# A change to a kernel

A Trainium2 kernel in raw Bass. Each change is traced through the code before it is run; then its result is given, and at the end why.

## The inputs

From the reference program:

~~~python
D_MODEL = 1024
BATCH = 1
SEQ = 512
DEPTH = 1
N_META = 16
GRID_W = 64
NA_WIN_ROWS = 8
NA_WIN_COLS = 16
NA_HEADS = 8
NA_HEAD_DIM = 64
NA_WIDTH = NA_HEADS * NA_HEAD_DIM
GLA_HEADS = 4
GLA_DK = 64
GLA_DV = 128
GLA_KW = GLA_HEADS * GLA_DK
GLA_VW = GLA_HEADS * GLA_DV
GLA_GATE_RANK = 16
GLA_GATE_TAU = 16.0
GLA_CHUNK = 64
MIX_WIDTH = NA_WIDTH + GLA_VW
IN_COLS = 3 * NA_WIDTH + 2 * GLA_KW + 2 * GLA_VW + 2 * GLA_GATE_RANK
D_FF = 2816
CONV_W = 3
RMS_EPS = 1e-6
N_HEADS = 8
HEAD_DIM = 64
ATTN_WIDTH = N_HEADS * HEAD_DIM
IDX_HEADS = 8
IDX_DIM = 64
TOPK_MAX = 256
Q_BLOCK = 128
CONV_CH = 512
CONV_WIDTH = 31
D_FF_2 = -(-8 * D_MODEL // (3 * 256)) * 256
N_MOD = 6
EPS = 1e-6
_drawn_inputs = setup_inputs
def setup_inputs(seed=0):
    out = dict(first_inputs(seed))
    for name, value in second_inputs(seed + 1).items():
        if name != "x":
            out[name + "_2"] = value
    return out
def setup_inputs(seed=0):
    import zlib
    import numpy as np
    out = dict(_drawn_inputs(seed))
    spreads = {}
    factors = {'ffn_conv_b': 3.201,
     'norm_mix_g_2': 8.0,
     'b_dw_2': 23.913,
     'conv_ln_g_2': 37.753,
     'conv_ln_b_2': 39.032,
     'norm_ffn_g_2': 8.0,
     'b_ada_2': 4.335,
     'norm_final_g_2': 7.697}
    for name, (base, spread) in spreads.items():
        noise = np.random.default_rng([zlib.crc32(name.encode()), seed]).standard_normal(out[name].shape)
        drawn = base * np.exp(spread * noise) if base else spread * noise
        out[name] = __import__('jax').numpy.asarray(drawn.astype(out[name].dtype))
    for name, factor in factors.items():
        out[name] = (out[name] * factor).astype(out[name].dtype)
    return out
~~~

## The kernel

This version passes the check below. Parts that the changes do not touch are left out, as marked.

~~~python
import numpy as np
import concourse.bass as bass
from concourse import mybir
from contextlib import ExitStack
F32 = mybir.dt.float32
F32R = mybir.dt.float32r
I32 = mybir.dt.int32
ALU = mybir.AluOpType
ACT = mybir.ActivationFunctionType
AX = mybir.AxisListType
P = 128
D = 1024
KD = D // P
SEQ = 512
META = 16
T = META + SEQ
EPS = 1e-6
GRID_W, GRID_R = 64, 8
NA_H, DH = 8, 64
GLA_H, DK, DV, CHUNK = 4, 64, 128, 64
NCHUNK = SEQ // CHUNK + 1
RANK = 16
ZW = 2 * RANK
DFF = 2816
JF = DFF // P
CONVF = 3
CONV_CH, CONV_W = 512, 31
NMOD = 6
UROW = 576
FT0 = 12
FT = T - FT0
TOPK = 128
TAKEN = -3e38
RING = 4
BLK = 8
ADA_RING = 5
ADA_EARLY = 40
VECS = [("mix_pre", 8), ("na_gain", 4), ("gate_bias", 4), ("gla_gain", 1), ("mix_post", 8),
        ("ffn_pre", 8), ("cw", 44 * CONVF), ("cb", 44), ("ffn_post", 8),
        ("mix2", 8), ("w_dw", 4 * CONV_W), ("b_dw", 4), ("ln_g", 4), ("ln_b", 4), ("ffn2", 8),
        ("b_ada", 48), ("final", 8), ("c", 8), ("eps", 1)]
VCOL = {}
_at = 0
for _n, _w in VECS:
    VCOL[_n] = _at
    _at += _w
NVEC = _at
UNITS = [("z", 1), ("q_gl", 2), ("k_gl", 2), ("v_gl", 4), ("mixed", 16), ("w_o", 8), ("ffn_in", 2 * JF), ("ffn_out", 24),
         ("u2", 8), ("qi2", 4), ("ki2", 1), ("q2", 4), ("k2", 4), ("v2", 4),
         ("ga2", 8), ("gb2", 8), ("proj2", 8), ("out2", 8), ("ffn_in2", 2 * JF), ("ffn_out2", 24)]
U0 = {}
_at = 0
for _n, _w in UNITS:
    U0[_n] = _at
    _at += _w
NUNIT = _at
T0 = {}
_at = 0
for _n, _w in UNITS:
    T0[_n] = _at
    _at += {"ffn_out": 8, "ffn_out2": 0, "proj2": 16, "out2": 0}.get(_n, _w)
# ... lines 62 to 68 stand in the diff
def na_places(a):
    c0, W = na_window(a)
    body, meta = (META, 0) if a < 2 else (0, 8 * W)
    bias = (0, 272, 288, 688)[a]
    return c0, W, body, meta, bias
def na_window(a):
    lo, hi = max(0, 16 * (a - 1)), min(GRID_W, 16 * (a + 2))
    return lo, hi - lo
def chunk_place(c):
    if c == 0:
        return 4, 0, META, 0
    return (c - 1) // 2, CHUNK * ((c - 1) % 2), CHUNK, META + CHUNK * (c - 1)
def conv_order():
    order = [(0, k) for k in range(14)]
    for j in range(3):
        first = [(j, k) for k in range(14, CONV_W)]
        second = [(j + 1, k) for k in range(14)]
        for i, op in enumerate(first):
            order.append(op)
            if i < len(second):
                order.append(second[i])
    return order + [(3, k) for k in range(14, CONV_W)]
def ada_by(j):
    return min(ADA_EARLY, ADA_RING + 5 * j // 3)
def gate_pieces(st):
    share = [4, 5] * 4 + [2, 2, 2, 2, 2, 2, 2, 2] + [3, 3, 2]
    first = 4 + sum(share[:st])
    return list(range(first, first + share[st]))
def build(nc, wstream, ada, hT, vecs, consts, masks, scanm, bias, up, out):
    ctx = ExitStack()
    with ctx:
        def sb(name, shape, at, dt=F32):
            return nc.alloc_sbuf_tensor_at(name, shape, dt, offset=at)
        class Signals(dict):
            def __missing__(self, name):
                self[name] = ctx.enter_context(nc.semaphore(name))
                return self[name]
        s = Signals()
        at = 16512
        h = sb("h", [P, KD, T], at); at += KD * T * 4
        U_AT = at
        uhi = sb("uhi", [P, KD, UROW], at, F32R)[:, :, 0:T]; at += KD * UROW * 4
        ulo = sb("ulo", [P, KD, UROW], at, F32R)[:, :, 0:T]; at += KD * UROW * 4
        xhi = sb("xhi", [P, KD, SEQ], U_AT + 512, F32R)
        xlo = sb("xlo", [P, KD, SEQ], U_AT + 512 + KD * SEQ * 4, F32R)
        raw = sb("raw", [P, RING, BLK * P], at)
        wlo = sb("wlo", [P, RING, BLK * P], at, F32R); at += RING * BLK * P * 4
        whi = sb("whi", [P, RING, BLK * P], at, F32R); at += RING * BLK * P * 4
        vec = sb("vec", [P, NVEC], at); at += -(-4 * NVEC // 64) * 64
        ident = sb("ident", [P, P], at); at += 512
        ones = sb("ones", [P, P], at); at += 512
        small = sb("small", [P, 160], at); at += 640
        A0 = -(-at // 64) * 64
        def arena(offset):
            return A0 + offset
        def v(name, k=0, n=1):
            return vec[:, VCOL[name] + k:VCOL[name] + k + n]
        csilu = small[:, 0:8]
        mod = small[:, 8:56]
        gm2 = small[:, 56:64]
        gf2 = small[:, 64:72]
# ... lines 130 to 347 left out
        def _(pe):
# ... lines 349 to 498 left out
            def piece(x):
                i, r = x // 4, x % 4
                n, t = U0["mixed"] + i, T0["mixed"] + i
                if r == 0:
                    unit_ready(n)
                    pe.wait_ge(s["evac_done"], t if i else t - 1)
                ins = product(G[:, 0], n % RING, [(k, k) for k in (2 * r, 2 * r + 1)], uhi, ulo, 0, T,
                              first=(r == 0), last=(r == 3), halves=None if MIXED[i][0] == "g" else ROWS4)
                if r == 3:
                    ins.then_inc(s["unit_used"], 1)
# ... lines 509 to 513 left out
            for x in range(4):
                piece(x)
# ... lines 516 to 518 left out
            for i in range(5):
# ... lines 520 to 522 left out
                if i < 4:
                    piece(4 + i)
            pe.wait_ge(s["kend_done"], 4)
            for i in range(5):
# ... lines 527 to 530 left out
                piece(8 + i)
            for i in range(NCHUNK - 1):
# ... lines 533 to 545 left out
                piece(13 + i)
# ... lines 547 to 579 left out
            piece(21)
            for i in range(5):
# ... lines 582 to 584 left out
                piece(22 + i)
            piece(27)
# ... lines 587 to 611 left out
                    pe.wait_ge(s["na_s"], st)
                else:
                    pe.wait_ge(s["gln_done"], 4)
                first = 8 * c0 + (META if a >= 2 else 0)
                for par in range(2):
                    last = pe.matmul(B4[:, par, 0:8 * W + META], qna[par * DH:(par + 1) * DH, hp, META + P * a:META + P * (a + 1)],
                                     kna[par * DH:(par + 1) * DH, hp, first:first + 8 * W + META], start=True, stop=True)
                last.then_inc(s["na_s_ps"], 1)
            def na_transposes(st):
                c0, W, body, meta, _bias = na_places(st % 4)
                nb = W // 16
                turned_free(st)
                pe.wait_ge(s["vna_done"], 1 + sum(st >= x for x in (5, 9, 13)))
                if st >= 12:
                    pe.wait_ge(s["meta_s_read"], 1)
                if st >= 13:
                    pe.wait_ge(s["meta_pt"], 1)
                for par in range(2):
                    pe.wait_ge(s["na_p"], 2 * st + par + 1)
                    for b in range(nb):
                        pe.transpose(B4[:, 2 + par, b * P:(b + 1) * P],
                                     sc[:, st % 3, par, body + b * P:body + (b + 1) * P], ident[:, :])
                    pe.transpose(B4[0:META, 2 + par, nb * P:(nb + 1) * P], sc[:, st % 3, par, meta:meta + META], ident[:, :])\
                        .then_inc(s["na_t_ps"], 1)
            def na_values(st):
                hp, a = st // 4, st % 4
                c0, W = na_window(a)
                nb = W // 16
                if a == 0 and hp >= 1:
                    pe.wait_ge(s["na_rb"], hp)
                if a == 0 and hp >= 2:
                    pe.wait_ge(s["na_div"], hp - 1)
                if st == 0:
                    pe.wait_ge(s["gln_done"], 3)
                pe.wait_ge(s["vna_done"], hp + 1)
                pe.wait_ge(s["na_pt0"], st + 1)
                pe.wait_ge(s["na_pt1"], st + 1)
                for b in range(nb + 1):
                    n, tile = (P, c0 // 16 + b) if b < nb else (META, 4)
                    for par in range(2):
                        hh = 2 * hp + par
                        last = pe.matmul(G[par * DH:(par + 1) * DH, 1, hp % 2, a * P:(a + 1) * P],
                                         vna[0:n, tile, hh * DH:(hh + 1) * DH], pt[0:n, st % 2, par, b * P:(b + 1) * P],
                                         start=(b == 0), stop=(b == nb))
                last.then_inc(s["na_o_ps"], 1)
            def na_factors(hp):
                pe.wait_ge(s["na_rinv"], hp + 1)
                if hp >= 1:
                    pe.wait_ge(s["na_div"], hp)
                for a in range(4):
                    last = pe.transpose(G[:, 1, (hp + 1) % 2, a * P:(a + 1) * P],
                                        rbn[:, 2 * a:2 * a + 2, :].rearrange("p a d -> p (a d)"), ident[:, :])
                last.then_inc(s["na_r_ps"], 1)
            def meta_turn():
                pe.wait_ge(s["na_o_scaled"], 1)
                for f in range(4):
                    last = pe.transpose(G[:, 0, 1, f * META:(f + 1) * META], metok[:, f * P:(f + 1) * P], ident[0:META, 0:META])
                last.then_inc(s["na_turned"], 1)
            pe.wait_ge(s["gln_done"], 2)
            values_by_token(0)
            for st in range(18):
# ... lines 673 to 687 stand in the diff
                if st in (5, 9, 13):
                    turned_free(st)
                    values_by_token((st - 1) // 4)
                if st == 12:
                    turned_free(st)
                    for par in range(2):
                        for hp in range(4):
                            last = pe.matmul(B4[0:META, 2 + par, hp * META:(hp + 1) * META],
                                             qna[par * DH:(par + 1) * DH, hp, 0:META],
                                             kna[par * DH:(par + 1) * DH, hp, 0:META], start=True, stop=True)
                    last.then_inc(s["meta_s_ps"], 1)
                if st == 13:
                    pe.wait_ge(s["meta_e"], 1)
                    for hh in range(NA_H):
                        last = pe.transpose(B4[0:META, 3, P + hh * META:P + (hh + 1) * META],
                                            msc[:, hh * META:(hh + 1) * META], ident[0:META, 0:META])
                    last.then_inc(s["meta_t_ps"], 1)
                if st == 14:
                    pe.wait_ge(s["meta_pt"], 1)
                    pe.wait_ge(s["evac_done"], T0["w_o"])
                    for hh in range(NA_H):
                        i = 4 * (hh % 2) + hh // 2
                        last = pe.matmul(G[0:META, 0, 0, hh * DH:(hh + 1) * DH], mpt[:, i * META:(i + 1) * META],
                                         vna[0:META, 4, hh * DH:(hh + 1) * DH], start=True, stop=True)
                    last.then_inc(s["meta_o_ps"], 1)
                if st == 16:
                    meta_turn()
            W2 = U0["w_o"]
            def mixed_blocks(x, blocks, first, last):
                for i, k in enumerate(blocks):
                    split_ready("mix", k - 4 if k >= 4 else k + 4)
                    ins = product(G[:, 1 - x], (W2 + x) % RING, [(k, k)], uhi, ulo, FT0, FT,
                                  first=(first and i == 0), last=(last and i == len(blocks) - 1))
                return ins
            unit_ready(W2 + 1)
            pe.wait_ge(s["meta_kept"], 1)
            mixed_blocks(1, (4, 5, 6, 7), True, False)
            pe.wait_ge(s["na_s"], 16)
            pe.wait_ge(s["na_acc"], 3)
            for x in range(2):
                pe.matmul(B4[:, x, 0:T // 2], ones[:, :], accn[:, x * (T // 2):(x + 1) * (T // 2)], start=True, stop=False)
            pe.wait_ge(s["na_sq"], 4)
            pe.matmul(B4[:, 0, META:T // 2], ones[:, :], sqn[:, 1, META:T // 2], start=False, stop=True)
            pe.matmul(B4[:, 1, 0:T // 2], ones[:, :], sqn[:, 1, T // 2:T], start=False, stop=True).then_inc(s["na_ss"], 1)
            unit_ready(W2)
            pe.wait_ge(s["na_div"], 4)
            mixed_blocks(0, (4, 5, 6, 7), True, False)
            for k in range(4):
                for x in range(2):
                    last = mixed_blocks(x, (k,), False, k == 3)
                    if k == 3:
                        last.then_inc(s["unit_used"], 1)
            for i in range(2, 7):
                fm_tile(U0["w_o"] + i, T0["w_o"] + i, FT0, FT, order=GLA_FIRST)
            n, t, hw = U0["w_o"] + 7, T0["w_o"] + 7, FT // 2
            unit_ready(n)
            tile_free(t)
            product(G[:, t % 2, 0:1], n % RING, [(k, k) for k in GLA_FIRST], uhi, ulo, FT0, hw).then_inc(s["tile_half"], 1)
            product(G[:, t % 2, 1:2], n % RING, [(k, k) for k in GLA_FIRST[:4]], uhi, ulo, FT0 + hw, hw, last=False)
            sum_half("mix_post", 0)
            product(G[:, t % 2, 1:2], n % RING, [(k, k) for k in GLA_FIRST[4:]], uhi, ulo, FT0 + hw, hw, first=False)\
# ... lines 749 to 890 left out
                    pe.wait_ge(s["ln_added"], 6)
                    pe.matmul(G[:, 0, 1, :], ones[:, :], lnt[:, 0, :], start=True, stop=True).then_inc(s["ln_ps"], 1)
            def gate_piece(x):
                quarter(*(("ga2", x // 4) if x < 32 else ("gb2", x // 4 - 8)), x % 4)
            def scores2(r):
                b, m = r // 4, r % 4
                if r >= 1:
                    pe.wait_ge(s["s2_read"], 2 * r)
                else:
                    pe.wait_ge(s["idx_acc"], 24)
                    pe.wait_ge(s["evac_done"], T0["k2"] + 4)
                for par in range(2):
                    last = pe.matmul(B4[:, par, 0:P * (b + 1)], q2[par * 64:(par + 1) * 64, m, P * b:P * (b + 1)],
                                     k2[par * 64:(par + 1) * 64, m, 0:P * (b + 1)], start=True, stop=True)
                last.then_inc(s["s2_ps"], 1)
            def transposes2(r):
                b = r // 4
                for par in range(2):
                    pe.wait_ge(s["p2_done"], 2 * r + par + 1)
                    if r >= 1:
                        pe.wait_ge(s["pt2_done"], 2 * r + par - 1)
                    for c in range(b + 1):
                        last = pe.transpose(G[:, par, 1, c * P:(c + 1) * P], S2[:, 2 * (r % 2) + par, c * P:(c + 1) * P], ident[:, :])
                    last.then_inc(s["t2_ps"], 1)
            def values2(r):
                b, m = r // 4, r % 4
                pe.wait_ge(s["pt2_done"], 2 * r + 2)
                if m == 0 and b >= 1:
                    pe.wait_ge(s["rb_done"], b)
                if m == 0 and b >= 2:
                    pe.wait_ge(s["al_done"], b - 1)
                for c in range(b + 1):
                    for par in range(2):
                        hh = 2 * m + par
                        last = pe.matmul(B4[par * 64:(par + 1) * 64, 2 + b % 2, m * P:(m + 1) * P],
                                         v2[:, c, hh * 64:(hh + 1) * 64], pt2[r % 2][:, par, c * P:(c + 1) * P],
                                         start=(c == 0), stop=(c == b))
                last.then_inc(s["o2_ps"], 1)
            def factors2(b):
                pe.wait_ge(s["rinv2"], b + 1)
                if b >= 1:
                    pe.wait_ge(s["al_done"], b)
                for m in range(4):
                    last = pe.transpose(B4[:, 2 + (b + 1) % 2, m * P:(m + 1) * P],
                                        rbc[:, 2 * m:2 * m + 2, :].rearrange("p a d -> p (a d)"), ident[:, :])
                last.then_inc(s["r2_ps"], 1)
            for x in range(3):
                gate_piece(x)
            scores2(0)
            pe.wait_ge(s["lnc_done"], 4)
            pe.wait_ge(s["lnv_read"], 1)
            pe.wait_ge(s["evac_done"], T0["v2"] + 4)
            for i in range(4):
                if i >= 2:
                    pe.wait_ge(s["v2_done"], i - 1)
                for f in range(4):
                    last = pe.transpose(G[:, i % 2, 1, f * P:(f + 1) * P], v2T[:, f, i * P:(i + 1) * P], ident[:, :])
                last.then_inc(s["v2_ps"], 1)
            gate_piece(3)
            pe.wait_ge(s["v2_done"], 4)
            for st in range(19):
# ... lines 952 to 968 stand in the diff
                unit_ready(n)
                if i == 0:
                    pe.wait_ge(s["cl_done"], 4)
                if i == 1:
                    pe.wait_ge(s["pt2_done"], 32)
                    pe.wait_ge(s["al_done"], 4)
                for ct in range(2):
                    x = 2 * i + ct
                    pe.wait_ge(s["evac_done"], T0["proj2"] + (x - 1 if i == 0 else x - 3))
                    last = product(proj_bank(x).unsqueeze(1), n % RING, [(4 * ct + k, k) for k in range(4)], hi, lo, 0, SEQ)
                    last.then_inc(s["proj_first" if ct == 0 else "unit_used"], 1)
            pe.wait_ge(s["evac_done"], T0["out2"] - 2)
            two_tiles(U0["out2"], T0["out2"], lambda k: pe.wait_ge(s["ml_done"], k + 1), mh, ml, W=SEQ,
                      free=lambda t: None)
            for i in range(2, 8):
                n, t = U0["out2"] + i, T0["out2"] + i
                unit_ready(n)
                residual_free("out2", i)
                if i < 7:
                    product(G[:, t % 2], n % RING, [(k, k) for k in range(KD)], mh, ml, 0, SEQ).then_inc(s["unit_used"], 1)
                else:
                    product(G[:, t % 2, 0:1], n % RING, [(k, k) for k in range(KD)], mh, ml, 0, HW).then_inc(s["tile_half"], 1)
                    product(G[:, t % 2, 1:2], n % RING, [(k, k) for k in range(4)], mh, ml, HW, HW, last=False)
                    sum_half("ffn2", 0)
                    product(G[:, t % 2, 1:2], n % RING, [(k, k) for k in range(4, KD)], mh, ml, HW, HW, first=False)\
                        .then_inc(s["unit_used"], 1)
            sum_half("ffn2", 1)
            ffn_in("ffn_in2", "ffn2", SEQ)
            mod_turned(5, ada_sum, G[:, :, 1, :])
            ffn_out("ffn_out2", lambda t: residual_free("ffn_out2", t - T0["ffn_out2"]))
        @block.scalar
        def _(act):
            rounded = [0]
            def hi_through(n):
                while rounded[0] <= min(n, NUNIT - 1):
                    m = rounded[0]
                    act.wait_ge(s[f"unit_in{m % RING}"], 16 * (m // RING) + 16)
                    act.activation(whi[:, m % RING, :], raw[:, m % RING, :], ACT.Copy).then_inc(s["unit_hi"], 1)
                    rounded[0] += 1
            def ln_and_exp():
                nc.scalar.preload_act_table_set("natural_log_exp_and_others")
            def square(norm, k, src):
                r, W = NORMS[norm]
                depth = square_depth(norm)
                if k >= depth:
                    if norm in ADDED:
                        act.wait_ge(s["sq_added"], added_before(norm) + k + 1 - depth)
                    else:
                        act.wait_ge(s["sq_used"], KD * unadded(norm) + k - 1)
                act.activation(scratch(norm)[0][:, k % depth, 0:W], src, ACT.Square).then_inc(s["sq_done"], 1)
            def root(norm):
                r, W = NORMS[norm]
                nh, hw = norm_halves(W)
                rstd = scratch(norm)[2]
                if norm in ADDED:
                    act.wait_ge(s["ss_ps"], ADDED.index(norm) + 1)
                else:
                    act.wait_ge(s["sq_used"], KD * (unadded(norm) + 1))
                act.activation(rstd[:, 0:W].rearrange("p (x w) -> p x w", x=nh), B4[:, 0:nh, 0:hw], ACT.Ln,
                               bias=v("eps"), scale=1.0 / D).then_inc(s["ln_done"], 1)
# ... lines 1029 to 1138 left out
            def after_piece(x):
                if x % 4 == 3:
                    i = x // 4
                    hi_through(U0["mixed"] + i + RING - 1)
                    if i == 4:
                        act.wait_ge(s["evac_done"], T0["mixed"] + 4)
                        act.activation(csilu, v("c", 0, 8), ACT.Silu).then_inc(s["csilu"], 1)
                        act.activation(sg[:, :, :], sg[:, :, :], ACT.Silu).then_inc(s["sg_done"], 1)
                        ln_and_exp()
            for x in range(4):
                after_piece(x)
            for i in range(5):
                n = P if i < 4 else META
                act.wait_ge(s["vgl_ps"], i + 1)
                act.activation(vgl[0:n, i, :], B4[0:n, i % 4, :], ACT.Copy).then_inc(s["vgl_done"], 1)
                if i < 4:
                    after_piece(4 + i)
            act.wait_ge(s["vgl_ps"], 5)
            for i in range(5):
                n = P if i < 4 else META
                act.wait_ge(s["kend_ps"], i + 1)
                act.activation(kendT[0:n, i, :], B4[0:n, (i + 1) % 4, :], ACT.Copy).then_inc(s["kendT_done"], 1)
                after_piece(8 + i)
            for x in range(13, 22):
                after_piece(x)
            for i in range(5):
                n, t0 = (P, META + P * i) if i < 4 else (META, 0)
                act.wait_ge(s["ogl_ps"], i + 1)
                for par in range(2):
                    ins = act.activation(oT[:, par:4:2, t0:t0 + n],
                                         G[:, 1, par, 0:2 * P].rearrange("p (a n) -> p a n", a=2)[:, :, 0:n], ACT.Copy)
                ins.then_inc(s["ogl_done"], 1)
                after_piece(22 + i)
            act.wait_ge(s["ogl_done"], 5)
            for hh in range(GLA_H):
                act.activation(gsq[:, hh, :], oT[:, hh, :], ACT.Square).then_inc(s["gsq_done"], 1)
            after_piece(27)
            for hh in range(GLA_H):
                act.wait_ge(s["gss_ps"], hh + 1)
                bank = G[:, 1, :, 0:T // 2] if hh == 2 else B4[:, 2 * (hh % 3 % 2):2 * (hh % 3 % 2) + 2, 0:T // 2]
                act.activation(grs[:, hh, :].rearrange("p (x w) -> p x w", x=2), bank, ACT.Ln,
                               bias=v("eps"), scale=1.0 / DV).then_inc(s["gln_done"], 1)
            def vna_evac(hp):
                act.wait_ge(s["vna_ps"], hp + 1)
                act.activation(vna[:, 0:4, hp * P:(hp + 1) * P], B4[:, 2, :].rearrange("p (a n) -> p a n", a=4), ACT.Copy)
                act.activation(vna[0:META, 4, hp * P:(hp + 1) * P], B4[0:META, 3, 0:P], ACT.Copy).then_inc(s["vna_done"], 1)
            def na_exp(st):
                hp, a = st // 4, st % 4
                W = na_window(a)[1]
                act.wait_ge(s["na_nmx"], st + 1)
                if a == 0 and hp >= 2:
                    act.wait_ge(s["na_rinv"], hp - 1)
                for par in range(2):
                    act.activation(sc[:, st % 3, par, 0:8 * W + META], sc[:, st % 3, par, 0:8 * W + META], ACT.Exp,
                                   bias=nmx[:, 2 * (st % 3) + par:2 * (st % 3) + par + 1],
                                   accum_out=row_sum[:, hp % 2, 2 * a + par:2 * a + par + 1]).then_inc(s["na_p"], 1)
            def na_pt_evac(st):
                nb = na_window(st % 4)[1] // 16
                act.wait_ge(s["na_t_ps"], 2 * st + 1)
                if st >= 2:
                    act.wait_ge(s["na_o_ps"], st - 1)
                act.activation(pt[:, st % 2, 0, 0:(nb + 1) * P], B4[:, 2, 0:(nb + 1) * P], ACT.Copy).then_inc(s["na_pt0"], 1)
            def na_factor_kept(hp):
                act.wait_ge(s["na_r_ps"], hp + 1)
                if hp >= 1:
                    act.wait_ge(s["na_div"], hp)
                act.activation(rbs[:, :], G[:, 1, (hp + 1) % 2, :], ACT.Copy).then_inc(s["na_rb"], 1)
            def na_square(hp):
                act.wait_ge(s["na_div"], hp + 1)
                if hp >= 2:
                    act.wait_ge(s["na_acc"], 1)
                act.activation(sqn[:, hp % 2, META:T], otT[:, hp, META:T], ACT.Square).then_inc(s["na_sq"], 1)
            vna_evac(0)
# ... lines 1212 to 1223 stand in the diff
                    act.activation(grs[:, :, :], grs[:, :, :], ACT.Exp, scale=-0.5).then_inc(s["grs_done"], 1)
                if st in (3, 7):
# ... lines 1226 to 1232 stand in the diff
                    act.activation(msc[:, :], msc[:, :], ACT.Exp).then_inc(s["meta_e"], 1)
                    act.wait_ge(s["meta_t_ps"], 1)
                if st in (5, 9, 13):
                    vna_evac((st - 1) // 4)
                if st == 13:
                    act.activation(mpt[:, :], B4[0:META, 3, P:2 * P], ACT.Copy).then_inc(s["meta_pt"], 1)
                if st in (14, 15):
                    act.wait_ge(s["unit_used"], U0["w_o"])
                    for k in (0, 1) if st == 14 else (2, 3):
                        act.wait_ge(s["ogl_out"], k + 1)
                        act.activation(uhi[:, 4 + k, :], oT[:, k, :], ACT.Copy).then_inc(s["uhi_done"], 1)
                if st in (6, 10, 14):
                    na_square((st - 6) // 4)
                if st == 16:
                    act.wait_ge(s["na_turned"], 1)
                    act.activation(otT[:, :, 0:META], G[:, 0, 1, 0:4 * META].rearrange("p (f n) -> p f n", f=4), ACT.Copy)\
                        .then_inc(s["meta_kept"], 1)
                    act.wait_ge(s["meta_kept"], 1)
                    act.activation(sqm[:, :, :], otT[:, :, 0:META], ACT.Square).then_inc(s["meta_sq"], 1)
                if st in (5, 9, 13, 17):
                    na_factor_kept((st - 5) // 4)
            na_square(3)
            act.wait_ge(s["na_ss"], 1)
            act.activation(rstdn[:, :].rearrange("p (x w) -> p x w", x=2), B4[:, 0:2, 0:T // 2], ACT.Ln,
                           bias=v("eps"), scale=1.0 / 512).then_inc(s["na_ln"], 1)
            act.wait_ge(s["na_ln"], 1)
            act.activation(rstdn[:, :], rstdn[:, :], ACT.Exp, scale=-0.5).then_inc(s["na_rstd"], 1)
            for f in range(4):
                act.wait_ge(s["na_u"], f + 1)
                act.activation(uhi[:, f, :], sqn[:, f % 2, :], ACT.Copy).then_inc(s["uhi_done"], 1)
            ln_and_exp()
            for i in range(7):
                t = T0["w_o"] + i
                evac("w_o", i, m1[:, i, :], W=FT, ahead=0)
                act.wait_ge(s["evac_done"], t + 1)
                square("mix_post", i, m1[:, i, :])
                hi_through(U0["w_o"] + i + RING - 1)
            t = T0["w_o"] + 7
            for half in range(2):
                cols = slice(FT // 2 * half, FT // 2 * (half + 1))
                if half == 0:
                    act.wait_ge(s["tile_half"], HALVED.index("mix_post") + 1)
                else:
                    act.wait_ge(s["unit_used"], U0["w_o"] + 8)
                square_half("mix_post", half, G[:, t % 2, half, 0:FT // 2])
                act.activation(m1[:, 7, cols], G[:, t % 2, half, 0:FT // 2], ACT.Copy)\
                    .then_inc(s["half_step" if half == 0 else "evac_done"], 1)
                hi_through(U0["w_o"] + 7 + RING - 1)
                root_half("mix_post", half)
            for k in range(KD):
                act.wait_ge(s["h_done"], k + 1)
                square("ffn_pre", k, h[:, k, FT0:T])
                act.activation(uhi[:, k, 0:FT], h[:, k, FT0:T], ACT.Copy, scale=v("ffn_pre", k)).then_inc(s["uhi_done"], 1)
            root("ffn_pre")
            def ffn_act(p):
                x = p % 3
                for n in (U0["ffn_in"] + 2 * p, U0["ffn_in"] + 2 * p + 1):
                    tile_ready(n)
                    hi_through(n + RING - 1)
                act.wait_ge(s["conv_done"], 2 * p + 2)
# ... lines 1293 to 1499 left out
        def _(dve):
# ... lines 1501 to 1643 left out
            def after_piece(x):
                if x % 4 < 3:
                    return
                i = x // 4
                kind, m = MIXED[i]
                dve.wait_ge(s["unit_used"], U0["mixed"] + i + 1)
                if kind == "g":
                    normed(sg[:, m, :], G[:, 0])
                elif kind == "v":
                    if m >= 2:
                        dve.wait_ge(s["vna_ps"], m - 1)
                    evac_columns(i, vT[:, m % 2, :])
                else:
                    evac_columns(i, (qna if kind == "q" else kna)[:, m, :])
            for x in range(13):
                after_piece(x)
            dve.memset(S[:, 0, 0, :, :], 0.0)
            link(dve.memset(S[:, 1, NCHUNK - 1, :, :], 0.0))
            for i in range(NCHUNK - 1):
# ... lines 1663 to 1671 left out
                after_piece(13 + i)
            dve.wait_ge(s["gmask_in"], 16)
            link(dve.memset(Amat[:, :, :], 0.0))
            for i in range(5):
# ... lines 1676 to 1681 left out
                        if d == 1:
                            link(last)
                        last = dve.copy_predicated(
                            Amat[0:n, i % 2, 256 * par:256 * par + 256].rearrange("p (a c) -> p a c", a=2)[:, :, 0:n],
                            gmask[0:n, d, 0:n].unsqueeze(1).broadcast_to([n, 2, n]),
                            B4[0:n, 2 * (i % 2) + par, 256 * d:256 * d + 256].rearrange("p (a c) -> p a c", a=2)[:, :, 0:n])
                last.then_inc(s["amat_done"], 1)
                after_piece(21 + i)
            after_piece(26)
            after_piece(27)
            def gla_output(hh):
                dve.wait_ge(s["grs_done"], 1)
                dve.wait_ge(s["sg_done"], 1)
                link(dve.scalar_tensor_tensor(oT[:, hh, :], oT[:, hh, :], v("gla_gain"), grs[:, hh, :],
                                              ALU.mult, ALU.mult))
                dve.tensor_tensor(oT[:, hh, :], oT[:, hh, :], sg[:, hh, :], ALU.mult).then_inc(s["ogl_out"], 1)
            def na_soft(st):
                hp, a = st // 4, st % 4
                c0, W, body, meta, first = na_places(a)
                b = st % 3
                N = 8 * W + META
                if a == 0:
                    dve.wait_ge(s[f"bias_in{hp % 2}"], 16 * (hp // 2) + 16)
                dve.wait_ge(s["na_s_ps"], st + 1)
                if st >= 3:
                    dve.wait_ge(s["na_t_ps"], 2 * (st - 2))
                dve.scalar_tensor_tensor(sc[:, b, :, 0:N], B4[:, 0:2, 0:N], DH ** -0.5, biasn[:, hp % 2, :, first:first + N],
                                         ALU.mult, ALU.add).then_inc(s["na_s"], 1)
                dve.wait_ge(s["na_s"], st + 1)
                dve.tensor_reduce(nmx[:, 2 * b:2 * b + 2], sc[:, b, :, 0:N], AX.X, ALU.max, negate=True)\
                   .then_inc(s["na_nmx"], 1)
            def na_pt_copy(st):
                nb = na_window(st % 4)[1] // 16
                dve.wait_ge(s["na_t_ps"], 2 * st + 2)
                if st >= 2:
                    dve.wait_ge(s["na_o_ps"], st - 1)
                dve.tensor_copy(pt[:, st % 2, 1, 0:(nb + 1) * P], B4[:, 3, 0:(nb + 1) * P]).then_inc(s["na_pt1"], 1)
            def na_inverse(hp):
                dve.wait_ge(s["na_p"], 8 * (hp + 1))
                link(dve.reciprocal(rinv, row_sum[:, hp % 2, :]))
                if hp >= 1:
                    dve.wait_ge(s["na_r_ps"], hp)
                dve.tensor_copy(rbn[:, :, :], rinv.unsqueeze(2).broadcast_to([P, 8, DH])).then_inc(s["na_rinv"], 1)
            def na_divide(hp):
                dve.wait_ge(s["na_rb"], hp + 1)
                dve.wait_ge(s["na_o_ps"], 4 * (hp + 1))
                dve.tensor_tensor(otT[:, hp, META:T].rearrange("p (r c) -> p c r", r=GRID_R),
                                  G[:, 1, hp % 2, :].rearrange("p (c r) -> p c r", r=GRID_R),
                                  rbs[:, :].rearrange("p (c r) -> p c r", r=GRID_R), ALU.mult).then_inc(s["na_div"], 1)
            def na_add(hp):
                dve.wait_ge(s["na_sq"], hp + 1)
                a = accn[:, META:T]
                if hp >= 2:
                    dve.wait_ge(s["na_acc"], 1)
                dve.tensor_tensor(a, sqn[:, 0, META:T] if hp == 1 else a, sqn[:, hp % 2, META:T], ALU.add).then_inc(s["na_acc"], 1)
            def gla_low(k):
                dve.wait_ge(s["uhi_done"], SPLITS["mix"] + k + 1)
                dve.tensor_tensor(ulo[:, 4 + k, :], oT[:, k, :], uhi[:, 4 + k, :].bitcast(F32), ALU.subtract)\
                   .then_inc(s["ulo_done"], 1)
            for st in range(18):
# ... lines 1742 to 1748 stand in the diff
                if st == 13:
                    dve.wait_ge(s["meta_s_ps"], 1)
                    ms = msc.rearrange("p (h k) -> p h k", h=NA_H)
                    dve.tensor_scalar(msc.rearrange("p (a n) -> p a n", a=2), B4[0:META, 2:4, 0:64],
                                      DH ** -0.5, None, ALU.mult).then_inc(s["meta_s_read"], 1)
                    dve.wait_ge(s["meta_s_read"], 1)
# ... lines 1755 to 1764 stand in the diff
                    na_inverse(st // 4 - 1)
                if st in (11, 15):
                    na_add(st // 4 - 1)
                if st == 15:
                    link(dve.tensor_reduce(mx[0:META].rearrange("p (b a) -> p a b", a=2),
                                           ms.rearrange("p (a b) k -> p a b k", a=2), AX.X, ALU.add))
                    link(dve.reciprocal(mx[0:META], mx[0:META]))
                    dve.wait_ge(s["meta_o_ps"], 1)
                    dve.tensor_tensor(metok[:, :].rearrange("p (h e) -> p h e", h=NA_H),
                                      G[0:META, 0, 0, :].rearrange("p (h e) -> p h e", h=NA_H),
                                      mx[0:META].unsqueeze(2).broadcast_to([META, NA_H, DH]), ALU.mult)\
                       .then_inc(s["na_o_scaled"], 1)
                    gla_low(0)
                    gla_low(1)
                if st == 16:
                    gla_low(2)
                    gla_low(3)
            dve.wait_ge(s["meta_sq"], 1)
            dve.tensor_reduce(accn[:, 0:META], sqm[:, :, :].rearrange("p f n -> p n f"), AX.X, ALU.add).then_inc(s["na_acc"], 1)
            na_divide(3)
            dve.wait_ge(s["na_rstd"], 1)
            for f in range(5):
                if f < 4:
                    if f >= 2:
                        dve.wait_ge(s["ulo_done"], SPLITS["mix"] + 4 + f - 1)
                    dve.scalar_tensor_tensor(sqn[:, f % 2, :], otT[:, f, :], v("na_gain", f), rstdn[:, :], ALU.mult, ALU.mult)\
                       .then_inc(s["na_u"], 1)
                if f >= 1:
                    q = f - 1
                    dve.wait_ge(s["uhi_done"], SPLITS["mix"] + 4 + q + 1)
                    dve.tensor_tensor(ulo[:, q, :], sqn[:, q % 2, :], uhi[:, q, :].bitcast(F32), ALU.subtract)\
                       .then_inc(s["ulo_done"], 1)
            for k in range(1, KD - 1):
                add_square("mix_post", k)
            dve.wait_ge(s["half_step"], HALF_SQUARED["mix_post"] + 2)
            dve.wait_ge(s["rstd_done"], 2)
            for k in range(KD + 2):
                if k < KD:
                    if k >= 2:
                        dve.wait_ge(s["h_done"], k - 1)
                    dve.scalar_tensor_tensor(ub2[:, k % 2, 0:FT], m1[:, k, 0:FT], v("mix_post", k), rstd2[:, 0:FT],
                                             ALU.mult, ALU.mult).then_inc(s["normed"], 1)
                if 1 <= k <= KD:
                    q = k - 1
                    dve.wait_ge(s["normed"], q + 1)
                    dve.tensor_tensor(h[:, q, FT0:T], h[:, q, FT0:T], ub2[:, q % 2, 0:FT], ALU.add).then_inc(s["h_done"], 1)
                if k >= 2:
                    q = k - 2
                    dve.wait_ge(s["uhi_done"], SPLITS["ffn_pre"] + q + 1)
                    dve.scalar_tensor_tensor(ulo[:, q, 0:FT], h[:, q, FT0:T], v("ffn_pre", q), uhi[:, q, 0:FT].bitcast(F32),
                                             ALU.mult, ALU.subtract).then_inc(s["ulo_done"], 1)
            dve.wait_ge(s["ulo_done"], SPLITS["ffn_pre"] + KD)
            dve.wait_ge(s["rstd_done"], 3)
            def take(p, half):
                n, t = U0["ffn_in"] + 2 * p + half, T0["ffn_in"] + 2 * p + half
                dve.wait_ge(s["unit_used"], n + 1)
                if p >= 3:
                    dve.wait_ge(s["conv_done"], 2 * p - 5 + half)
                dve.tensor_tensor((av, ag)[half][:, p % 3, 0:FT].rearrange("p (x w) -> p x w", x=2), G[:, t % 2, 0:2, 0:FT // 2],
                                  rstdf[:, :].rearrange("p (x w) -> p x w", x=2), ALU.mult).then_inc(s["evac_done"], 1)
# ... lines 1825 to 1993 left out
            def soft2(r):
# ... lines 1995 to 1997 left out
                x, ps = S2[:, 2 * (r % 2):2 * (r % 2) + 2, 0:W], B4[:, 0:2, 0:W]
# ... lines 1999 to 2001 left out
                link(dve.scalar_tensor_tensor(ps, mask, -1e30 if b else 1.0, ps, ALU.mult, ALU.add))
                if r >= 2:
                    dve.wait_ge(s["t2_ps"], 2 * r - 2)
                for par in range(2):
                    dve.scalar_tensor_tensor(x[:, par, :], dtab[:, 384 - P * b:384 - P * b + W], 2.0 ** -(2 * m + par + 1), ps[:, par, :],
# ... lines 2007 to 2212 left out
~~~

## The check

Each version is built for the chip and then run in the instruction-level simulator with its race detector on. The run must end, and the outputs must be finite and agree with the reference within bounds. A version can fail by a data race, a semaphore race, a deadlock, NaN or inf, wrong values, a read of memory that it has not written, or a refusal by the build. The simulator fills memory that was never written with NaN and refuses most reads of bytes that still belong to an earlier tile. The race detector takes semaphore waits and drains, with what follows from them, as order. Queue order serves between TensorE's matmuls and transposes, except in the row-tile case below; on another engine it does not order a compute instruction's write after an earlier compute instruction's read, whatever the distance. It also counts as data races, when nothing orders them, two engines on one PSUM bank and 32-partition quadrant, reads included; two matmuls from different row tiles of one tiling mode into one bank and quadrant; and two Pool instructions in which different Q7 cores both read or both write the same 16 partitions, the cores being counted from each operand's start partition. A wait on an engine's compute instruction covers its earlier compute instructions. Most reads of SBUF or PSUM bytes last written under another tensor's name are refused, padding included.

## Change 1, to the kernel above

~~~diff
--- before.py
+++ after.py
@@ -62,7 +62,7 @@
 MIXED = [("g", 0), ("g", 1), ("g", 2), ("g", 3), ("q", 0), ("k", 0), ("v", 0),
          ("q", 1), ("k", 1), ("v", 1), ("q", 2), ("k", 2), ("v", 2), ("q", 3), ("k", 3), ("v", 3)]
 GLA_PIECES = 28
-NA_SHARE = [3, 2, 3, 2, 3, 3, 2, 3, 2, 3, 3, 3, 2, 2, 0, 0, 0, 0]
+NA_SHARE = [4, 2, 2, 4, 2, 2, 4, 2, 2, 4, 2, 2, 2, 2, 0, 0, 0, 0]
 def na_pieces(st):
     first = GLA_PIECES + sum(NA_SHARE[:st])
     return list(range(first, first + NA_SHARE[st]))
@@ -673,15 +673,11 @@
                 ps = na_pieces(st)
                 if st < 16:
                     na_scores(st)
-                for x in ps[0:1]:
-                    piece(x)
                 if 1 <= st <= 16:
                     na_transposes(st - 1)
-                for x in ps[1:2]:
-                    piece(x)
                 if 2 <= st <= 17:
                     na_values(st - 2)
-                for x in ps[2:3]:
+                for x in ps:
                     piece(x)
                 if st in (5, 9, 13, 17):
                     na_factors((st - 5) // 4)
@@ -952,17 +948,15 @@
                 ps = gate_pieces(st)
                 if 1 <= st < 16:
                     scores2(st)
-                for x in ps[0:2]:
-                    gate_piece(x)
                 if 1 <= st <= 16:
                     transposes2(st - 1)
-                for x in ps[2:4]:
-                    gate_piece(x)
                 if 2 <= st <= 17:
                     values2(st - 2)
+                for x in ps[0:3]:
+                    gate_piece(x)
                 if st >= 5 and st % 4 == 1:
                     factors2(st // 4 - 1)
-                for x in ps[4:]:
+                for x in ps[3:]:
                     gate_piece(x)
             for i in range(8):
                 n, hi, lo = U0["proj2"] + i, (ch, ah)[i % 2], (cl, al)[i % 2]
@@ -1212,12 +1206,8 @@
             act.wait_ge(s["gln_done"], 4)
             for st in range(18):
                 ps = na_pieces(st)
-                for x in ps[0:1]:
-                    after_piece(x)
                 if 1 <= st <= 16:
                     na_pt_evac(st - 1)
-                for x in ps[1:2]:
-                    after_piece(x)
                 if st < 16:
                     na_exp(st)
                 if st == 0:
@@ -1226,7 +1216,7 @@
                     act.wait_ge(s["na_s"], st + 1)
                     hp = st // 4 + 2
                     act.dma_start(biasn[:, hp % 2, :, :], bias[:, hp, :, :]).then_inc(s[f"bias_in{hp % 2}"], 16)
-                for x in ps[2:3]:
+                for x in ps:
                     after_piece(x)
                 if st == 13:
                     act.wait_ge(s["meta_s"], 1)
@@ -1742,7 +1732,9 @@
                 ps = na_pieces(st)
                 if st < 16:
                     na_soft(st)
-                for x in ps[0:1]:
+                if 1 <= st <= 16:
+                    na_pt_copy(st - 1)
+                for x in ps:
                     after_piece(x)
                 if 1 <= st <= 4:
                     gla_output(st - 1)
@@ -1755,10 +1747,6 @@
                     link(dve.tensor_reduce(mx[0:META], ms, AX.X, ALU.max))
                     dve.tensor_tensor(ms, ms, mx[0:META].unsqueeze(2).broadcast_to([META, NA_H, META]), ALU.subtract)\
                        .then_inc(s["meta_s"], 1)
-                if 1 <= st <= 16:
-                    na_pt_copy(st - 1)
-                for x in ps[1:3]:
-                    after_piece(x)
                 if st in (6, 10, 14):
                     na_divide(st // 4 - 1)
                 if st in (4, 8, 12, 16):
~~~

### Trace

1. Hunks in order.
 - `NA_SHARE`: how many quarter-products ("pieces") of the mixed units fall in each of the 18 NA steps.
 - PE NA loop: pieces were spread around `na_transposes` and `na_values`, and now all follow `na_values`. Touches G[:,0], `unit_used`, `evac_done`.
 - PE second-block loop: gate pieces move behind `values2` as `ps[0:3]`, with `ps[3:]` after `factors2`.
 - ACT NA loop (two hunks): `after_piece` calls move behind `na_exp` and the bias DMA. Touches whi, `unit_hi`.
 - DVE NA loop (two hunks): `na_pt_copy(st - 1)` moves from after the `st == 13` block to directly after `na_soft(st)`, and all pieces follow it. Touches pt, B4 bank 3, `na_t_ps`, `na_pt1`, and its place relative to `meta_s_ps`, `meta_s_read`, `meta_s`.

2. Share totals. Old: 3+2+3+2+3+3+2+3+2+3+3+3+2+2 = 36. New: 4+2+2+4+2+2+4+2+2+4+2+2+2+2 = 36. With GLA_PIECES = 28 that reaches 64 = 16 units × 4. New running sums: 4, 6, 8, 12, 14, 16, 20, 22, 24, 28, 30, 32, 34, 36. All three engines call `na_pieces`, so their counts match.

3. Are units ready before their readers? The last piece of unit i has offset 4i+3−28.
 - q1 (i=7) is offset 3, step 0. k1 (i=8) is offset 7, step 2 (running sum 8). Scores of head pair 1 start at step 4.
 - v1 (i=9), offset 11, ends in step 3; `values_by_token(1)` is at step 5.
 - q2 (i=10), offset 15, ends in step 5; k2 (i=11), offset 19, in step 6; their scores start at step 8.
 - v2 (i=12), offset 23, ends in step 8; the token product is at 9.
 - q3 (i=13), offset 27, ends in step 9; k3 (i=14), offset 31, in step 11; scores start at 12.
 - v3 (i=15), offset 35, ends in step 13, and PE runs `piece` before `values_by_token(3)` in that step.
 The placement closes.

4. Does v evacuation block? `dve.wait_ge(s["vna_ps"], m - 1)` for m=2 needs 1, for m=3 needs 2. The products `values_by_token(0)` (before the loop) and `(1)` (step 5) precede steps 8 and 13. Closed.

5. PE middle trip, st=6. `na_scores(6)` goes first, then `na_transposes(5)`, which needs `na_p` 11 and 12. ACT issued `na_exp(5)` in its step 5, before its step-5 pieces. `na_values(4)` needs `na_pt0` and `na_pt1` at 5, both made in step 5 on ACT and DVE. Then the four pieces run, each new unit waiting `evac_done` for the unit before. DVE evacuates after `na_pt_copy(5)`, whose transposes PE issued before those pieces. No cycle on this trip.

6. ACT. `na_pt_evac(st-1)` now precedes the pieces; it waits `na_t_ps >= 2*(st-1)+1`. PE issues those transposes before its own step-st pieces, so ACT's later piece work is not a prerequisite of them beyond rounding for earlier units. `hi_through` at unit n rounds unit n+3, three ahead. No cycle appears in the printed waits.

7. DVE, first trips. st=0: `na_soft(0)`, then the pieces. st=1: `na_soft(1)`, then `na_pt_copy(0)` waits `na_t_ps >= 2`. PE's `na_transposes(0)` needs `na_p` 1 and 2 from `na_exp(0)`, which follows `na_nmx` 1. Satisfied.

8. DVE, st=13: does `na_pt_copy(12)` depend on the block it has been moved in front of? The new order is `na_soft(13)`, `na_pt_copy(12)`, pieces, then the `if st == 13:` block. The copy waits `dve.wait_ge(s["na_t_ps"], 2 * st + 2)` with argument 12, so 26. Each `na_transposes` call gives 2 increments, one per `par`; calls 0..11 give 24. The value 26 needs call 12.

9. PE's call 12, in loop step 13, runs `if st >= 12: pe.wait_ge(s["meta_s_read"], 1)` before any transpose, with argument st=12, so the wait applies. The printed increment of `meta_s_read` is the DVE `tensor_scalar(msc..., B4[0:META, 2:4, 0:64], ...)` ending `.then_inc(s["meta_s_read"], 1)`. It sits in the `if st == 13:` block, now behind `na_pt_copy(12)`.
 So DVE waits for PE's transposes 12, and PE waits for a DVE instruction queued behind that wait. VectorE's queue is strict FIFO in the Trainium skill's PSUM page, and the wait stands in DVE's own stream, so the block cannot overtake it.

10. Could anything else let the transposes go? `meta_s_ps` is raised by PE in step 12, ahead of this point, so the meta scores are ready, but only DVE reads them. ACT in step 13 starts with `na_pt_evac(12)`, waiting `na_t_ps >= 25`, so it stalls as well. In the earlier order the `st == 13` block preceded `na_pt_copy(12)`, which broke the cycle. The cycle is certain.

11. Later places. The gate loop: `gate_pieces` gives 2 to 5 per step, and `ps[0:3]` with `ps[3:]` covers each once, in order. It lies beyond the stall and is never reached. Bank clashes before step 13: pieces use G[:,0], values and factors G[:,1], scores and transposes B4, and the `evac_done` wait at each unit's first piece still guards G[:,0]. The moved copy keeps its `na_t_ps` and `na_o_ps` waits. Nothing racy is seen.

12. Weighing: the three-way stall at step 13 happens on every schedule: DVE on `na_t_ps` 26, PE on `meta_s_read` 1, ACT on `na_t_ps` 25. No earlier fault was found. The forecast is a deadlock.

Verdict before the run: it deadlocks (chance of passing: 3 in 100).

### Result

The version deadlocked.

~~~text
DeadlockException: Deadlock detected!
simulate(): machine quiescent with 17 timeline(s) still parked — deadlock:
  core 0 I-10787: parked on SemWait { wait: SyncWait { sync_type: semaphore, id: 160, ant_name: Some("na_t_ps"), wait_mode: sem_ge_imm, wait_value: Some(25), wait_reg: None }, receive_overhead_ns: 4 }
  core 0 I-12616: parked on SemWait { wait: SyncWait { sync_type: semaphore, id: 160, ant_name: Some("na_t_ps"), wait_mode: sem_ge_imm, wait_value: Some(26), wait_reg: None }, receive_overhead_ns: 11 }
  core 0 I-252: parked on SemWait { wait: SyncWait { sync_type: semaphore, id: 117, ant_name: Some("unit_used"), wait_mode: sem_ge_imm, wait_value: Some(25), wait_reg: None }, receive_overhead_ns: 0 }
  core 0 I-3098: parked on SemWait { wait: SyncWait { sync_type: semaphore, id: 169, ant_name: Some("meta_s_read"), wait_mode: sem_ge_imm, wait_value: Some(1), wait_reg: None }, receive_overhead_ns: 12 }
  core 0 I-805: parked on SemWait { wait: SyncWait { sync_type: semaphore, id: 131, ant_name: Some("unit_hi"), wait_mode: sem_ge_imm, wait_value: Some(28), wait_reg: None }, receive_overhead_ns: 35 }
[cut]
~~~

## Trying a fix

Step 9 found it: `na_t_ps` 26 is `na_pt_copy(12)`, 25 `na_pt_evac(12)`, `meta_s_read` 1 the wait in `na_transposes(12)`. Moving only the copy fails: `after_piece(63)` needs PE's step-13 pieces, behind those transposes. Copy and pieces must both follow the `st == 13` block.

~~~diff
--- before.py
+++ after.py
@@ -1733,8 +1733,4 @@
                 if st < 16:
                     na_soft(st)
-                if 1 <= st <= 16:
-                    na_pt_copy(st - 1)
-                for x in ps:
-                    after_piece(x)
                 if 1 <= st <= 4:
                     gla_output(st - 1)
@@ -1748,4 +1744,8 @@
                     dve.tensor_tensor(ms, ms, mx[0:META].unsqueeze(2).broadcast_to([META, NA_H, META]), ALU.subtract)\
                        .then_inc(s["meta_s"], 1)
+                if 1 <= st <= 16:
+                    na_pt_copy(st - 1)
+                for x in ps:
+                    after_piece(x)
                 if st in (6, 10, 14):
                     na_divide(st // 4 - 1)
~~~

The block needs only `meta_s_ps`, raised in PE's step 12, so `meta_s_read` now comes before DVE waits for `na_t_ps` 26 or for the last mixed unit. The copy still precedes all pieces, and every piece is still handled once. `gla_output` again precedes the copy, as in the passing version. The remaining risk is the regrouped gate pieces in the second loop, which the stall hid and whose consumers are left out; it keeps the forecast below certainty. Chance of passing: 80 in 100.

The patched version passed the check.

The run confirms that the cycle is gone and that the regrouped gate pieces pass in the simulator; a chip was not tried. The patch cures the fault by restoring the order. Against change 1, the order that DVE executes differs only in steps 1 to 4 and 13; in the other steps nothing runs between `na_soft` and the copy. Step 13 needs the new order. In steps 1 to 4 `gla_output` now precedes the copy and the pieces, which the cure does not need. Placing only the block before the copy would have kept more of the change.

## Why change 1 failed

The rule: an increment that another engine needs before it can satisfy a wait must not stand behind that wait in the same engine's stream. It comes from the code's waits plus the Trainium skill's PSUM page, which calls VectorE's queue strict FIFO. In the kernel before the change, the copy and `ps[1:3]` stood after the `st == 13` block, which protected these lines. The same cycle would hang a chip (not run).

The trace in hindsight. The forecast was right. Steps 8 and 9 decided it, and step 10 gave ACT's wait; all three values stand in the message. Recounted, the share totals of step 2, the step numbers of every unit in step 3 and the count of step 8 hold. Step 9 checked the printed increment only. Step 11's gate loop was beyond the stall, while its view of the banks covered the steps before it; the patched version keeps the changed gate loop and the moves on PE and ACT, which settles those doubts for the simulator. The trace did not note that the DVE pieces of step 13, moved before the block, would block by themselves.

To carry over. When a wait is moved earlier in one engine's stream, list the increments it now precedes and check whether any other engine needs one of them before it can satisfy that wait; run the special steps such as `st == 13`, as well as a middle trip.
